# A change to a kernel

A Trainium2 kernel in Tile. Each change is traced through the code before it is run; then its result is given, and at the end why.

## The inputs

From the reference program:

~~~python
D_MODEL = 2048
BATCH = 1
SEQ = 256
DEPTH = 1
NUM_MIXERS = 2
EPS = 1e-6
ATT_HEAD_DIM = 64
ATT_Q_HEADS = D_MODEL // ATT_HEAD_DIM
ATT_KV_HEADS = ATT_Q_HEADS // 8
ATT_GROUP = ATT_Q_HEADS // ATT_KV_HEADS
WINDOW = 128
ATT_BLOCK = WINDOW
ROPE_THETA = 10000.0
QKV_WIDTH = (ATT_Q_HEADS + 2 * ATT_KV_HEADS) * ATT_HEAD_DIM
SSM_D_INNER = 2 * D_MODEL
SSM_HEAD_DIM = 64
SSM_HEADS = SSM_D_INNER // SSM_HEAD_DIM
SSM_GROUPS = 8
SSM_HEADS_PER_GROUP = SSM_HEADS // SSM_GROUPS
SSM_STATE = 128
SSM_CONV = 4
SSM_CHUNK = 256
SSM_CONV_DIM = SSM_D_INNER + 2 * SSM_GROUPS * SSM_STATE
SSM_IN_WIDTH = SSM_D_INNER + SSM_CONV_DIM + SSM_HEADS
SSM_NORM_GROUP = SSM_D_INNER // SSM_GROUPS
D_FF = -(-(8 * D_MODEL) // (3 * 256)) * 256
N_ATTN_LAYERS = (DEPTH + NUM_MIXERS - 1) // NUM_MIXERS
N_SSM_LAYERS = DEPTH // NUM_MIXERS
N_MEM = 256
GLA_HEADS = 4
GLA_DV = D_MODEL // 2
GLA_DK = GLA_DV // 2
GLA_HK = GLA_DK // GLA_HEADS
GLA_HV = GLA_DV // GLA_HEADS
GLA_GATE_RANK = 16
def setup_inputs(seed=0):
    out = dict(first_inputs(seed))
    for name, value in second_inputs(seed + 1).items():
        if name != "x":
            out[name + "_2"] = value
    return out
def setup_inputs(seed=0):
    import zlib
    import numpy as np
    out = dict(_drawn_inputs(seed))
    spreads = {}
    factors = {'mixer_norm': 8.0,
     'ffn_norm': 4.322,
     'attn_q_norm': 8.0,
     'attn_k_norm': 8.0,
     'attn_sinks': 6.657,
     'g_mix_2': 3.804,
     'b_a_2': 4.585,
     'g_gla_2': 8.0,
     'pool_scale_2': 6.435,
     'g_cross_2': 8.0,
     'g_mem_2': 8.0,
     'g_ffn_2': 17.067,
     'conv_b_2': 17.382,
     'g_final_2': 7.991}
    for name, (base, spread) in spreads.items():
        noise = np.random.default_rng([zlib.crc32(name.encode()), seed]).standard_normal(out[name].shape)
        drawn = base * np.exp(spread * noise) if base else spread * noise
        out[name] = jnp.asarray(drawn.astype(out[name].dtype))
    for name, factor in factors.items():
        out[name] = (out[name] * factor).astype(out[name].dtype)
    return out
~~~

## The kernel

This version passes the check below. Parts that the changes do not touch are left out, as marked.

~~~python
from contextlib import ExitStack
import numpy as np
import concourse.bacc as bacc
import concourse.bass as bass
import concourse.tile as tile
from concourse import mybir
from concourse.bass_utils import run_bass_kernel_spmd
F32 = mybir.dt.float32
F32R = mybir.dt.float32r
I32 = mybir.dt.int32
AF = mybir.ActivationFunctionType
ALU = mybir.AluOpType
AX = mybir.AxisListType
PSUM = bass.MemoryType.PSUM
T, D, FF = 256, 2048, 5632
EPS = 1e-6
NEG = -1.0e30
TWO_PI = 2.0 * np.pi
VEC = {}
_at = 0
for _n, _w in (("mixer_norm", 16), ("ffn_norm", 16), ("g_mix_2", 16), ("g_cross_2", 16),
               ("g_mem_2", 16), ("g_ffn_2", 16), ("g_gla_2", 8), ("pool_scale_2", 8),
# ... lines 23 to 25 left out
NVEC = _at
RAW = 4
WBUF = 5
AHEAD = 3
PARTS = ((0,), (1, 2), (3, 4), (5, 6), (7, 8), (9, 10))
SEVEN1, SEVEN2 = (1, 3), (3,)
BRANCH = ((0,), (1,), (2, 3))
LEVELS = (64, 32, 16, 8, 4, 2, 1)
def _two_pi_parts():
    parts, rest = [], TWO_PI
    for bits in (3, 9, 15, 21):
        p = np.floor(rest * 2.0 ** bits) / 2.0 ** bits
        parts.append(float(p))
        rest -= p
    parts.append(float(np.float32(rest)))
    return parts
def build(tc, x, xT, memT, mem, pos, vec, rows, g_final, consts, lmask, pool_m,
          w_qkv, w_o, w_gate, w_up1, w_dn1, w_in, w_a, w_a2, b_a, w_pool, w_br, w_out,
          w_cq, w_ckv, w_co, w_up2, w_dn2, out):
    nc = tc.nc
    with ExitStack() as ctx:
        cp = ctx.enter_context(tc.tile_pool(name="cp", bufs=1))
        wp = ctx.enter_context(tc.tile_pool(name="wp", bufs=1))
        sp = ctx.enter_context(tc.tile_pool(name="sp", bufs=1))
        ps = ctx.enter_context(tc.tile_pool(name="ps", bufs=1, space=PSUM))
        _Net(tc, nc, cp, wp, sp, ps, locals()).run()
class _Job:
    def __init__(self, gen):
        self.gen, self.wait, self.done, self.out = gen, 0, False, None
    def step(self):
        self.wait -= 1
        if self.done or self.wait > 0:
            return
        try:
            self.wait = next(self.gen)
        except StopIteration as e:
            self.done, self.out = True, e.value
class _Net:
    def __init__(self, tc, nc, cp, wp, sp, ps, a):
        self.tc, self.nc, self.cp, self.wp, self.sp, self.ps = tc, nc, cp, wp, sp, ps
# ... lines 66 to 68 left out
        self.stream = self.plan()
# ... lines 70 to 79 left out
    def nm(self, s):
        self.uid += 1
        return f"{s}{self.uid}"
    def s4(self, shape, dt=F32):
        return self.sp.tile(shape, dt, name=self.nm("s4_"), tag="s4", bufs=21)
    def s2(self, shape, dt=F32):
        return self.sp.tile(shape, dt, name=self.nm("s2_"), tag="s2", bufs=12)
    def sm(self, shape):
        return self.sp.tile(shape, F32, name=self.nm("sm"), tag="sm", bufs=24)
    def bank(self, shape=(128, 512), tag="aux"):
        return self.ps.tile(list(shape), F32, name=self.nm(tag), tag=tag,
                            bufs={"acc": 4, "aux": 3, "po": 1}[tag])
    def spawn(self, gen):
        j = _Job(gen)
        self.jobs.append(j)
        j.step()
        return j
    def tick(self):
        for j in list(self.jobs):
            j.step()
        self.jobs = [j for j in self.jobs if not j.done]
    def need(self, x):
        if isinstance(x, _Job):
            while not x.done:
                x.wait = 0
                x.step()
            return x.out
        return x
    def finish(self):
        for j in list(self.jobs):
            self.need(j)
        self.jobs = []
    @staticmethod
    def order(chunks, late):
        o = [(c, g) for c, u in enumerate(chunks) for g in range(len(u))]
        if late:
            o.sort(key=lambda z: (z[0] // 2, max(0, z[1] + 3 - len(chunks[z[0]])) if z[0] < 2 else 0))
        return o
    @staticmethod
    def units(w, n, ks=range(4)):
        return [(w, n, k) for k in ks]
    @staticmethod
    def ffn_steps():
        prev = None
        for ks in PARTS:
            for i, c in enumerate(ks):
                yield c, None, None
                if prev:
                    for n in range(4 * i // len(ks), 4 * (i + 1) // len(ks)):
                        yield None, n, prev
            prev = ks
    def plan(self):
        p, U = [], self.units
        self.seven = set()
        def add(chunks, late=False):
            p.extend(chunks[c][g] for c, g in self.order(chunks, late))
        def pair(a, b, seven):
            for g in range(len(a)):
                if g in seven:
                    self.seven.add(len(p))
                p.extend((b[g], a[g]))
        def ffn(gate, up, off, down, seven):
            for c, n, ks in self.ffn_steps():
                if n is not None:
                    add([U(down, n, ks)])
                elif c:
                    pair(U(gate, c), U(up, c + off), seven)
                else:
                    add([U(gate, c), U(up, c + off)], True)
            add([U(down, n, PARTS[-1]) for n in range(4)])
        add([U("w_qkv", n) for n in (4, 0, 1, 2, 3)])
        add([U("w_o", n) for n in range(4)], True)
        ffn("w_gate", "w_up1", 0, "w_dn1", SEVEN1)
        add([U("w_in", n) for n in (0, 1)], True)
        add([U("w_in", n) for n in (2, 3, 6, 7, 4, 5)])
        for ns in BRANCH:
            add([U("w_in", 8 + 4 * j + n) for n in ns for j in range(2)])
            add([U("w_br", n, (2 * j, 2 * j + 1)) for n in ns for j in range(2)])
        add([U("w_out", n) for n in range(4)], True)
        add([U("w_cq", n) for n in range(4)], True)
        add([U("w_ckv", 4 * j + h) for h in range(4) for j in range(2)])
        add([U("w_co", n) for n in range(4)], True)
        ffn("w_up2", "w_up2", 11, "w_dn2", SEVEN2)
        return p
    def load_ahead(self, n):
        while self.loaded < min(n, len(self.stream)):
            w, c, k = self.stream[self.loaded]
            self.nc.sync.dma_start(self.new_raw(), self.a[w][c, k])
    def new_raw(self):
        raw = self.raws[self.loaded] = self.wp.tile([128, 4, 512], F32, name=self.nm("raw"), tag="raw", bufs=RAW)
        self.loaded += 1
        return raw
    def split_ahead(self, n):
        nc = self.nc
        while self.halves < min(n, len(self.tasks)):
# ... lines 175 to 180 left out
            h = self.wp.tile([128, 2, 512], F32R, name=self.nm("wh"), tag="wh", bufs=WBUF)
            l = self.wp.tile([128, 2, 512], F32R, name=self.nm("wl"), tag="wl", bufs=WBUF)
# ... lines 183 to 193 left out
    def form(self, u, i):
        nc = self.nc
        self.load_ahead(u + 2)
        b12, b22, b11, b21 = (self.raws[u + j][:, 2 * i:2 * i + 2] for j in range(2) for i in range(2))
        if i == 2:
            nc.vector.tensor_sub(b22, b22, b12)
            nc.vector.tensor_sub(b12, b12, b11)
            nc.vector.tensor_add(b11, b11, b22)
        if i == 5:
            nc.vector.tensor_sub(b21, b21, b11)
        return (b22, b11, b21, b11, b12, b22, b21)[i]
    def task(self):
        t = self.taken
        self.taken += 1
        self.split_ahead(t + 1 + AHEAD)
        return self.parts.pop(t)
    def weights(self, key):
        u = self.used
        self.used += 1
        assert self.stream[u] == key, (u, self.stream[u], key)
        for j in range(2):
            h, l = self.task()
            for i in range(2):
                yield h[:, i], l[:, i]
    def mm(self, o, act, k, t, w, first, last):
        nc = self.nc
        s = slice(t * 128, t * 128 + 128)
        (ah, al), (h, l) = act, w
        nc.tensor.matmul(o, ah[:, k, s], h, start=first, stop=False)
        nc.tensor.matmul(o, ah[:, k, s], l, start=False, stop=False)
        nc.tensor.matmul(o, al[:, k, s], h, start=False, stop=last)
    def gemm(self, chunks, acts, late=False):
        banks = {}
        for c, g in self.order([u for u, _ in chunks], late):
            units, done = chunks[c]
            if c not in banks:
                banks[c] = [self.bank(tag="acc") for _ in range(2)]
            acts[g] = self.need(acts[g])
            end = len(units) - 1
            for k, w in enumerate(self.weights(units[g])):
                for t in range(2):
                    self.mm(banks[c][t], acts[g], k, t, w, g == 0 and k == 0, g == end and k == 3)
                if g == end and k == 3:
                    done(banks[c])
                self.tick()
    def differences(self, acts, seven):
        nc = self.nc
        out = []
        for g, z in enumerate(acts):
# ... lines 243 to 247 left out
            if g not in seven:
                h, l = (self.s2([128, 4, 128], F32R) for _ in range(2))
                nc.vector.tensor_sub(p, p, q)
                nc.scalar.copy(h, p)
                nc.vector.tensor_sub(l, p, h.bitcast(F32))
            else:
                s = self.s4([128, 8, 128])
                nc.vector.tensor_add(s[:, 0:2], q[:, 0:2], q[:, 2:4])
                nc.vector.tensor_sub(s[:, 2:4], s[:, 0:2], p[:, 0:2])
                nc.vector.tensor_sub(s[:, 4:6], p[:, 0:2], q[:, 0:2])
                nc.vector.tensor_sub(s[:, 6:8], p[:, 2:4], s[:, 2:4])
                yield 1
                h, l = (self.s4([128, 8, 128], F32R) for _ in range(2))
                nc.scalar.copy(h, s)
                nc.vector.tensor_sub(l, s, h.bitcast(F32))
            out.append((h, l))
            yield 2
        return out
    def pair(self, left, right, acts, diffs, seven):
        nc = self.nc
        add = nc.vector.tensor_add
        acts = [self.need(z) for z in acts]
        p2, p4, p5, p3 = (self.bank(tag="acc") for _ in range(4))
        used = set()
        def product(o, z, k, t, stop):
            h, l = self.task()
            for i in range(2):
                self.mm(o, z, k + i, t, (h[:, i], l[:, i]), id(o) not in used, stop and i == 1)
                used.add(id(o))
            self.tick()
        o1 = None
        for g in range(len(acts)):
            A, S = acts[g], diffs[g]
            if g not in seven:
                for units in (right, left):
                    outs = ((p2, A, 0), (p4, A, 1)) if units is left else ((p5, A, 1), (p3, S, 0))
                    for k, w in enumerate(self.weights(units[g])):
                        for o, z, t in outs:
                            self.mm(o, z, k, t, w, id(o) not in used, False)
                            used.add(id(o))
                        self.tick()
                continue
            assert self.stream[self.used:self.used + 2] == [right[g], left[g]]
            self.used += 2
            if o1 is None:
                o1, o6, o7 = self.bank(), self.bank(), self.bank(tag="po")
            end = g == seven[-1]
            product(p3, S, 6, 0, end)
            product(o1, A, 0, 0, end)
            if end:
                u, a, b, c = (self.s2([128, 512]) for _ in range(4))
                nc.scalar.copy(u, o1)
            product(p2, A, 2, 0, end)
            if end:
                add(a, p2, u)
                yield a
            product(o6, S, 2, 0, end)
            if end:
                add(u, o6, u)
            product(p5, S, 0, 0, end)
            if end:
                add(b, p5, u)
                add(b, p3, b)
                yield b
            product(o7, S, 4, 0, end)
            if end:
                add(u, o7, u)
            product(p4, A, 2, 1, end)
        add(c, p4, u)
        add(u, p5, u)
        yield c
        yield u
    def group(self):
        return (self.s4([128, 4, 256], F32R), self.s4([128, 4, 256], F32R))
    def split(self, hl, k0, src, gain=None):
        nc = self.nc
        h, l = hl
        n = src.shape[1]
        if gain is None:
            nc.scalar.copy(h[:, k0:k0 + n], src)
            nc.vector.tensor_sub(l[:, k0:k0 + n], src, h[:, k0:k0 + n].bitcast(F32))
            return
        for j in range(n):
            g = gain[:, k0 + j:k0 + j + 1]
            nc.scalar.activation(h[:, k0 + j], src[:, j], AF.Identity, bias=0.0, scale=g)
            nc.vector.scalar_tensor_tensor(l[:, k0 + j], src[:, j], g, h[:, k0 + j].bitcast(F32),
                                           op0=ALU.mult, op1=ALU.subtract)
    def gains(self, name, g):
        s = VEC[name].start + 4 * g
        return self.vec[:, s:s + 4]
    def flip(self, srcs, k):
        b = self.bank((128, 2, 256))
        for j in range(2):
            for t in range(2):
                self.nc.tensor.transpose(b[:, j, t * 128:t * 128 + 128],
                                         srcs[t][:, (k + j) * 128:(k + j) * 128 + 128], self.ident)
        return b
    def group_job(self, srcs, gain=None, wait=3):
        yield wait
        hl = self.group()
        self.split(hl, 0, self.flip(srcs, 0), gain)
        yield 1
        self.split(hl, 2, self.flip(srcs, 2), gain)
        return hl
    def scaled(self, pss, sc, dst=None):
        dst = dst or [self.s2([128, 512]) for _ in range(2)]
        for t in range(2):
            self.nc.scalar.activation(dst[t], pss[t], AF.Identity, bias=0.0, scale=sc[:, t:t + 1])
        return dst
    def sumsq(self, src, ss):
        junk = (self.s2 if src.shape[-1] <= 512 else self.s4)([128, src.shape[-1]])
        self.nc.scalar.activation(junk, src, AF.Square, accum_out=ss)
    def power(self, out, var, n):
        self.nc.gpsimd.tensor_tensor(out, var, self.mhalf[:, :n], op=ALU.pow)
    def rstd(self, ss, width):
        nc = self.nc
        n = ss.shape[1]
        v = self.sm([128, n])
        nc.vector.tensor_reduce(v, ss, axis=AX.X, op=ALU.add)
        nc.vector.tensor_scalar(v, v, 1.0 / width, EPS, op0=ALU.mult, op1=ALU.add)
        r = self.sm([128, n])
        self.power(r, v, n)
        return r
    def new_ss(self):
        self.ss = self.sp.tile([128, 2, 4], F32, name=self.nm("ss"), tag="ss", bufs=2)
    def add_x(self, n, pss, gain):
        nc = self.nc
        s = slice(n * 512, n * 512 + 512)
        xs = [self.x[:, t, s] for t in range(2)]
        for t in range(2):
            nc.vector.tensor_add(xs[t], pss[t], xs[t])
        if gain is None:
            return
        for t in range(2):
            self.sumsq(xs[t], self.ss[:, t, n:n + 1])
        self.next.append(self.spawn(self.group_job(xs, self.gains(gain, n))))
    def residual(self, w, ks, acts, gain, late=False):
        self.next = []
        if gain is not None:
            self.new_ss()
        self.gemm([(self.units(w, n, ks), lambda pss, n=n: self.add_x(n, pss, gain)) for n in range(4)],
                  acts, late=late)
        if gain is not None:
            self.xacts, self.r = self.next, self.rstd(self.ss, D)
    def run(self):
        with self.tc.manual_schedule(engines={mybir.EngineType.PE}):
            self.setup()
            self.attention()
            self.swiglu()
            self.mixer()
            self.cross()
            self.conv_ffn()
    def setup(self):
        nc, a, cp = self.nc, self.a, self.cp
        self.vec = cp.tile([128, NVEC], F32, name="vec")
        nc.sync.dma_start(self.vec[:, 0:16], a["vec"][:, 0:16])
        self.con = cp.tile([128, 4, 128], F32, name="con")
# ... lines 405 to 407 left out
        self.mhalf = cp.tile([128, 16], F32, name="mhalf")
        nc.vector.memset(self.mhalf, -0.5)
        nc.scalar.copy(self.sm([128, 16]), self.mhalf)
        self.rows = cp.tile([128, 192], F32, name="rows")
        self.x = cp.tile([128, 2, D], F32, name="x")
        self.xacts = []
# ... lines 414 to 424 left out
    def load_flipped(self, raws, src):
        for j in range(2):
            self.nc.sync.dma_start(raws[j], src[:, 2 * j:2 * j + 2])
    def input_job(self, raws, gain, g, wait):
        if wait:
            yield wait
        hl = self.group()
        for i, raw in enumerate(raws):
            self.split(hl, 2 * i, raw, self.gains(gain, g))
        return hl
    def setup_job(self):
        nc, a, cp = self.nc, self.a, self.cp
        posi = cp.tile([128, 2], I32, name="posi")
# ... lines 438 to 456 left out
    def rope_tables(self, posi):
        nc, cp = self.nc, self.cp
        posf = cp.tile([128, 2], F32, name="posf")
# ... lines 460 to 462 left out
        self.nsink = cp.tile([128, 32], F32, name="nsink")
        nc.vector.tensor_scalar(self.nsink, self.sink, -1.0, None, op0=ALU.mult)
        ang = cp.tile([128, 2, 32], F32, name="ang")
# ... lines 466 to 468 left out
        k = cp.tile([128, 2, 64], F32, name="rk")
        r = cp.tile([128, 2, 64], F32, name="rr")
# ... lines 471 to 487 left out
        for i, g in enumerate((gq, gk)):
            t1 = cp.tile([128, 2, 64], F32, name=f"t1_{i}")
            t2 = cp.tile([128, 2, 64], F32, name=f"t2_{i}")
# ... lines 491 to 495 left out
            self.rope.append((t1, t2))
    def norm_rope(self, srcs, heads, ts, table, scale, outs, split=False):
        with self.tc.high_priority(offset=40):
            self.rotated(srcs, heads, ts, table, scale, outs, split)
    def rotated(self, srcs, heads, ts, table, scale, outs, split):
        nc = self.nc
        rss = []
# ... lines 503 to 528 left out
        def on_kv(pss):
            self.kv = self.spawn(self.kv_job(pss))
# ... lines 531 to 547 left out
        kT = self.s4([128, 4, 256])
# ... lines 549 to 555 left out
    def attn_job(self, g, qs):
# ... lines 557 to 562 left out
        kT, v = self.need(self.kv)
        qT = self.s4([128, 4, 256])
# ... lines 565 to 596 left out
        def totals(t):
            es = self.sm([128, 8])
            nc.vector.tensor_add(es, nm[t], self.sink[:, 8 * g:8 * g + 8])
            nc.scalar.activation(es, es, AF.Exp)
            nc.vector.tensor_add(den[t], den[t], es)
            nc.vector.reciprocal(den[t], den[t])
        def flipped(t, s):
            nb, hp = t + 1, 4 // (t + 1)
            b = self.bank((128, hp, nb, 128))
            for i in range(hp):
                for j in range(nb):
                    nc.tensor.transpose(b[:, i, j], s[:, i, j * 128:j * 128 + 128], self.ident)
            pt = self.s2([128, hp, nb, 128])
            nc.scalar.copy(pt, b)
            return pt
        def weighted(po, t, h0, pt):
            nb, hp = t + 1, 4 // (t + 1)
            for i in range(hp):
                for j in range(nb):
                    nc.tensor.matmul(po[:, h0 + i], pt[:, i, j], v[:, j, g * 64:g * 64 + 64],
                                     start=j == 0, stop=j == nb - 1)
        def rows(po, t):
            o = self.s2([128, 512])
            nc.vector.tensor_tensor(o.rearrange("p (h d) -> p h d", d=64), po,
                                    den[t].unsqueeze(2).to_broadcast([128, 8, 64]), op=ALU.mult)
            return o
# ... lines 623 to 634 left out
        po = self.bank((128, 8, 64), "po")
# ... lines 636 to 639 left out
        po, prev = None, None
# ... lines 641 to 650 left out
        o.append(rows(po, 1))
        hl = yield from self.group_job(o, wait=2)
        return hl
    def swiglu(self):
        nc, a = self.nc, self.a
        r, xacts = self.r, self.xacts
        def up(c):
            silu, hid = [], []
            def on_gate(G):
                for t in range(2):
                    silu.append(self.s2([128, 512]))
                    nc.scalar.activation(silu[t], G[t], AF.Silu, scale=r[:, t:t + 1])
            def on_up(U):
                for t in range(2):
                    nc.vector.scalar_tensor_tensor(silu[t], U[t], r[:, t:t + 1], silu[t],
                                                   op0=ALU.mult, op1=ALU.mult)
                hid.append(self.spawn(self.group_job(silu, wait=3 if c == 0 else 8)))
            if c == 0:
                self.gemm([(self.units(w, c), f) for w, f in (("w_gate", on_gate), ("w_up1", on_up))],
# ... lines 670 to 673 left out
            U = []
# ... lines 675 to 683 left out
    def ffn(self, up, w, last):
        hid = {}
        for c, n, ks in self.ffn_steps():
            if n is None:
                hid[c] = up(c)
                continue
            self.gemm([(self.units(w, n, ks), lambda pss: self.add_x(n, pss, None))], [hid[k] for k in ks])
            if n == 3:
                for k in ks:
                    del hid[k]
        last(w, PARTS[-1], [hid.pop(k) for k in PARTS[-1]])
    def mixer(self):
        nc = self.nc
        xacts, r = self.xacts, self.r
        rq = self.sm([128, 2])
        nc.vector.tensor_scalar(rq, r, 128.0 ** -0.5, None, op0=ALU.mult)
        def proj(c, done):
            return (self.units("w_in", c), done)
        def head_job(pss, sc):
            rows = self.scaled(pss, sc)
            yield 4
            dst = self.s4([128, 2, 4, 128])
            for t in range(2):
                b = self.bank((128, 4, 128))
                for h in range(4):
                    nc.tensor.transpose(b[:, h], rows[t][:, h * 128:h * 128 + 128], self.ident)
                nc.scalar.copy(dst[:, t], b)
                yield 1
            return dst
        qk = []
        self.gemm([proj(0, lambda p: qk.append(self.spawn(head_job(p, rq)))),
                   proj(1, lambda p: qk.append(self.spawn(head_job(p, r))))], xacts, late=True)
        gla = self.spawn(self.gla_job(xacts, r, qk))
        v, pacts, sr, gacts = [], [], [], []
        def on_v(p):
            t = self.s4([128, 2, 512])
            self.scaled(p, r, [t[:, i] for i in range(2)])
            v.append(t)
        def on_r(p):
            t = self.s4([128, 2, 512])
            for i in range(2):
                nc.scalar.activation(t[:, i], p[i], AF.Sigmoid, scale=r[:, i:i + 1])
                nc.vector.scalar_tensor_tensor(t[:, i], p[i], r[:, i:i + 1], t[:, i], op0=ALU.mult, op1=ALU.mult)
            sr.append(t)
            gacts.append(self.spawn(self.gla_out_job(len(sr) - 1, gla, v, t)))
        self.gemm([proj(2 + c, on_v) for c in range(2)], xacts)
        self.gemm([proj(6 + c, lambda p, c=c: pacts.append(self.spawn(self.pool_job(c, p, r)))) for c in range(2)],
                  xacts)
        self.gemm([proj(4 + c, on_r) for c in range(2)], xacts)
        macts, gates = [], {}
        def on_gate(p, n, j):
            for t in range(2):
                s = gates[n, j, t] = self.s2([128, 512])
                nc.scalar.activation(s, p[t], AF.Sigmoid, scale=r[:, t:t + 1])
        def on_branch(p, n, j):
            for t in range(2):
                nc.vector.tensor_mul(gates[n, j, t], p[t], gates[n, j, t])
                if j == 1:
                    nc.vector.tensor_add(gates[n, 0, t], gates[n, 0, t], gates[n, 1, t])
            if j == 1:
                macts.append(self.spawn(self.group_job([gates[n, 0, t] for t in range(2)])))
        for ns in BRANCH:
            self.gemm([proj(8 + 4 * j + n, lambda p, n=n, j=j: on_gate(p, n, j))
                       for n in ns for j in range(2)], xacts)
            for n in ns:
                for j, acts in enumerate((gacts, pacts)):
                    self.gemm([(self.units("w_br", n, (2 * j, 2 * j + 1)),
                                lambda p, n=n, j=j: on_branch(p, n, j))], acts)
        self.residual("w_out", range(4), macts, "g_cross_2", late=True)
    def gla_job(self, xacts, r, qk):
        nc, a, cp = self.nc, self.a, self.cp
# ... lines 755 to 767 left out
        pa = self.bank((32, 256))
        for k in range(16):
            for i, z in enumerate(self.need(xacts[k // 4])):
                nc.tensor.matmul(pa, whl[:, k], z[:, k % 4], start=k + i == 0, stop=k + i == 16)
            if k % 4 == 3:
                yield 1
        aT = self.s2([32, 256])
        nc.vector.tensor_copy(aT, pa)
        yield 1
        bT = self.s4([128, 2, 4, 128])
        z, e = self.s4([128, 2, 512]), self.s4([128, 2, 512])
        for t in range(2):
            pz = self.bank()
            nc.tensor.matmul(pz, aT[:, t * 128:t * 128 + 128], wa2, start=True, stop=True)
            nc.vector.scalar_tensor_tensor(z[:, t], pz, r[:, t:t + 1], ba, op0=ALU.mult, op1=ALU.add)
        nc.scalar.activation(e, z, AF.Abs)
        nc.scalar.activation(e, e, AF.Exp, scale=-1.0)
        nc.scalar.activation(e, e, AF.Ln, bias=1.0)
        nc.vector.scalar_tensor_tensor(z, z, 0.0, e, op0=ALU.min, op1=ALU.subtract)
        yield 9
        for t in range(2):
            b = self.bank((128, 4, 128))
            for h in range(4):
                nc.tensor.matmul(b[:, h], z[:, t, h * 128:h * 128 + 128], self.tri, start=True, stop=True)
            nc.scalar.copy(bT[:, t], b)
            yield 1
        qT, kT = (self.need(z) for z in qk)
        AT = self.s4([128, 2, 4, 128])
        nc.gpsimd.memset(AT, 0.0)
        IG = 1.0 / 16
# ... lines 798 to 810 left out
        def cross(t, li, L, m):
            right = lambda z: z.rearrange("p h (n s l) -> p h n s l", s=2, l=L)[:, :, :, 1]
            b = self.bank((128, 4, 64))
            bv, mv = b.rearrange("p h (n l) -> p h n l", l=L), right(m)
            for h in range(4):
                nc.tensor.matmul(bv[:, h], m[:, h], mv[:, h], start=True, stop=True)
            mask = right(lm[:, li:li + 1]).to_broadcast([128, 4, 64 // L, L])
            nc.vector.copy_predicated(right(AT[:, t]), mask, bv)
        def products(x, y):
            b = self.bank((128, 4, 128))
            for h in range(4):
                nc.tensor.matmul(b[:, h], x[:, h], y[:, h], start=True, stop=True)
            return b
# ... lines 824 to 835 left out
        nc.scalar.activation(e, e, AF.Exp, scale=-IG)
# ... lines 837 to 846 left out
    def gla_out_job(self, c, gla, v, sr):
        nc = self.nc
        yield 2
        AT, AX1 = self.need(gla)
        og = []
        for t in range(2):
            b = self.bank((128, 2, 256))
            ss = self.sm([128, 2])
            for i in range(2):
                h = 2 * c + i
                vs = slice(i * 256, i * 256 + 256)
                if t == 1:
                    nc.tensor.matmul(b[:, i], AX1[:, h], v[c][:, 0, vs], start=True, stop=False)
                nc.tensor.matmul(b[:, i], AT[:, t, h], v[c][:, t, vs], start=t == 0, stop=True)
            for i in range(2):
                self.sumsq(b[:, i], ss[:, i:i + 1])
            nc.vector.tensor_scalar(ss, ss, 1.0 / 256, EPS, op0=ALU.mult, op1=ALU.add)
            ro = self.sm([128, 2])
            self.power(ro, ss, 2)
            o = self.s2([128, 512])
            for i in range(2):
                vs = slice(i * 256, i * 256 + 256)
                nc.vector.scalar_tensor_tensor(o[:, vs], b[:, i], ro[:, i:i + 1], sr[:, t, vs],
                                               op0=ALU.mult, op1=ALU.mult)
            og.append(o)
            yield 1
        hl = yield from self.group_job(og, self.gains("g_gla_2", c))
        return hl
    def pool_job(self, c, pss, r):
        nc, a = self.nc, self.a
        p = self.s4([128, 2, 512])
        self.scaled(pss, r, [p[:, t] for t in range(2)])
        pm = self.s4([128, 2, 2, 256])
        nc.sync.dma_start(pm, a["pool_m"][c])
        wpl = self.s4([128, 2, 2, 256])
        nc.sync.dma_start(wpl, a["w_pool"][c])
        yield 6
        pooled = self.s4([128, 2, 2, 256])
        for g in range(2):
            b = self.bank((128, 2, 256))
            for ct in range(2):
                cs = slice(g * 256 + ct * 128, g * 256 + ct * 128 + 128)
                nc.tensor.matmul(b[:, ct], p[:, 0, cs], pm[:, g, 0], start=True, stop=False)
                nc.tensor.matmul(b[:, ct, 128:256], p[:, 1, cs], pm[:, g, 1, 128:256], start=False, stop=True)
            nc.scalar.copy(pooled[:, g], b)
            yield 1 + g
        hl = self.group()
        for g in range(2):
            b = self.bank((128, 2, 256))
            for dt in range(2):
                for ct in range(2):
                    nc.tensor.matmul(b[:, dt], wpl[:, g, ct, dt * 128:dt * 128 + 128], pooled[:, g, ct],
                                     start=ct == 0, stop=ct == 1)
            self.split(hl, 2 * g, b, self.gains("pool_scale_2", c))
            yield 1
        return hl
    def cross(self):
        nc, a = self.nc, self.a
        r, xacts = self.r, self.xacts
        rq = self.sm([128, 2])
        nc.vector.tensor_scalar(rq, r, 512.0 ** -0.5, None, op0=ALU.mult)
        ss = self.sm([128, 2, 4])
        macts, qT, oacts, kT = [], [], [], []
        def memory():
            yield 16
            for g in range(4):
                raws = [self.s2([128, 2, 256]) for _ in range(2)]
                self.load_flipped(raws, a["memT"][g])
                macts.append(self.spawn(self.input_job(raws, "g_mem_2", g, 4)))
                yield 6
            for t in range(2):
                raws = [self.s2([128, 512]) for _ in range(4)]
                for i, raw in enumerate(raws):
                    nc.sync.dma_start(raw, a["mem"][0, t * 128:t * 128 + 128, i * 512:i * 512 + 512])
                yield 4
                for i, raw in enumerate(raws):
                    nc.scalar.activation(raw, raw, AF.Square, accum_out=ss[:, t, i:i + 1])
                yield 1
            return self.rstd(ss, D)
        rm = self.spawn(memory())
        self.gemm([(self.units("w_cq", n),
                    lambda p: qT.append(self.spawn(self.group_job(self.scaled(p, rq))))) for n in range(4)], xacts, late=True)
        rm = self.need(rm)
        def on_k(p):
            kT.append(self.spawn(self.group_job(self.scaled(p, rm))))
        def on_v(p):
            hl = self.s4([128, 2, 512], F32R), self.s4([128, 2, 512], F32R)
            for t in range(2):
                h = hl[0][:, t]
                nc.scalar.activation(h, p[t], AF.Identity, bias=0.0, scale=rm[:, t:t + 1])
                nc.vector.scalar_tensor_tensor(hl[1][:, t], p[t], rm[:, t:t + 1], h.bitcast(F32),
                                               op0=ALU.mult, op1=ALU.subtract)
            h = len(oacts)
            oacts.append(self.spawn(self.cross_job(qT[h], kT[h], hl)))
        self.gemm([(self.units("w_ckv", 4 * j + h), f)
                   for h in range(4) for j, f in enumerate((on_k, on_v))], macts)
        self.residual("w_co", range(4), oacts, "g_ffn_2", late=True)
    def cross_job(self, qT, kT, v):
        nc = self.nc
        qT, kT = self.need(qT), self.need(kT)
        S = self.bank((128, 2, 256))
        for t in range(2):
            for k in range(4):
                self.mm(S[:, t], qT, k, t, [z[:, k] for z in kT], k == 0, k == 3)
            yield 1
        mx, den = self.sm([128, 2]), self.sm([128, 2])
        nc.vector.tensor_reduce(mx, S, axis=AX.X, op=ALU.max, negate=True)
        p = self.s2([128, 2, 256])
        for t in range(2):
            nc.scalar.activation(p[:, t], S[:, t], AF.Exp, bias=mx[:, t:t + 1], accum_out=den[:, t:t + 1])
        nc.vector.reciprocal(den, den)
        for t in range(2):
            nc.vector.tensor_scalar(p[:, t], p[:, t], den[:, t:t + 1], None, op0=ALU.mult)
        yield 3
        b = self.bank((128, 2, 256))
        for m in range(2):
            for t in range(2):
                nc.tensor.transpose(b[:, m, t * 128:t * 128 + 128], p[:, t, m * 128:m * 128 + 128], self.ident)
        pt = self.s2([128, 2, 256], F32R), self.s2([128, 2, 256], F32R)
        self.split(pt, 0, b)
        yield 2
        hl = self.group()
        for k in (0, 2):
            b = self.bank((128, 2, 256))
            for j in range(2):
                for m in range(2):
                    self.mm(b[:, j], v, m, k + j, [z[:, m] for z in pt], m == 0, m == 1)
            self.split(hl, k, b)
            yield 1
        return hl
    def conv_ffn(self):
        nc, a = self.nc, self.a
        xacts, r, vec = self.xacts, self.r, self.vec
        def conv(rows, c, k):
            b = self.flip(rows, k)
            y = self.s2([128, 2, 256])
            for j in range(2):
                f = 4 * c + k + j
                w0, w1, w2, bb = (vec[:, VEC[n].start + f:VEC[n].start + f + 1]
                                  for n in ("cw0", "cw1", "cw2", "conv_b_2"))
                nc.scalar.activation(y[:, j], b[:, j], AF.Identity, bias=bb, scale=w2)
                nc.vector.scalar_tensor_tensor(y[:, j, 1:256], b[:, j, 0:255], w1, y[:, j, 1:256],
                                               op0=ALU.mult, op1=ALU.add)
                nc.vector.scalar_tensor_tensor(y[:, j, 2:256], b[:, j, 0:254], w0, y[:, j, 2:256],
                                               op0=ALU.mult, op1=ALU.add)
            return y
        def conv_job(c, rows):
            yield 3 if c == 0 else 8
            hl = self.group()
            for k in (0, 2):
                yg = conv(rows[0], c, k)
                nc.scalar.activation(yg, yg, AF.Silu)
                yield 1
                yv = conv(rows[1], c + 11, k)
                nc.vector.tensor_mul(yg, yg, yv)
                self.split(hl, k, yg)
                yield 1
            return hl
        diffs = []
        def up(c):
            rows, hid = [], []
            def on_gate(p):
                rows.append(self.scaled(p, r))
            def on_val(p):
                rows.append(self.scaled(p, r))
                hid.append(self.spawn(conv_job(c, rows)))
            self.gemm([(self.units("w_up2", c + 11 * j), f)
                       for j, f in enumerate((on_gate, on_val))], xacts, late=True)
            return hid[0]
        def up7(c):
            if c == 0:
                hid = up(c)
                diffs.append(self.spawn(self.differences(xacts, SEVEN2)))
                return hid
            diffs[0] = self.need(diffs[0])
            rows = [[], []]
            for i, z in enumerate(self.pair(self.units("w_up2", c), self.units("w_up2", c + 11),
                                            xacts, diffs[0], SEVEN2)):
                nc.scalar.activation(z, z, AF.Identity, bias=0.0, scale=r[:, i // 2:i // 2 + 1])
                rows[i % 2].append(z)
            return self.spawn(conv_job(c, rows))
        def last(*z):
            diffs.clear()
            xacts.clear()
            self.final(*z)
        self.ffn(up7, "w_dn2", last)
    def final(self, w, ks, acts):
        nc, a = self.nc, self.a
        gf = [self.s4([128, 1024]) for _ in range(2)]
# ... lines 1036 to 1038 left out
        def add(n, t, ps):
            s = slice(n * 512, n * 512 + 512)
            xs = self.x[:, t, s]
            nc.vector.tensor_add(xs, ps, xs)
            self.sumsq(xs, self.ss[:, t, n:n + 1])
            if n < 3:
                nc.vector.tensor_mul(xs, xs, gf[n // 2][:, (n % 2) * 512:(n % 2) * 512 + 512])
        self.gemm([(self.units(w, n, ks), lambda pss, n=n: [add(n, t, pss[t]) for t in range(2)])
                   for n in range(3)], acts)
        acts = [self.need(z) for z in acts]
# ... lines 1049 to 1067 left out
def _units(w):
    K, N = w.shape
    return np.ascontiguousarray(w.reshape(K // 512, 4, 128, N // 512, 512).transpose(3, 0, 2, 1, 4))
def _cols(v):
    return v.reshape(-1, 128).T
def _flip(x):
    return np.ascontiguousarray(x.T.reshape(4, 4, 128, 256).transpose(0, 2, 1, 3))
# ... lines 1075 to 1120 left out
def kernel(**inputs):
    host = {n: np.ascontiguousarray(v) for n, v in arrays({n: np.asarray(v) for n, v in inputs.items()}).items()}
    nc = bacc.Bacc("TRN2", target_bir_lowering=False, num_devices=1)
    args = {n: nc.dram_tensor(f"in_{n}", v.shape, mybir.dt.from_np(v.dtype), kind="ExternalInput").ap()
            for n, v in host.items()}
    out = nc.dram_tensor("out_0", (1, T, D), F32, kind="ExternalOutput").ap()
    with tile.TileContext(nc) as tc:
        build(tc, out=out, **args)
    r = run_bass_kernel_spmd(nc, [{f"in_{n}": v for n, v in host.items()}], core_ids=[0])
    return r.results[0]["out_0"]
~~~

## The check

Each version is built for the chip and then run in the instruction-level simulator with its race detector on. The run must end, and the outputs must be finite and agree with the reference within bounds. A version can fail by a data race, a semaphore race, a deadlock, NaN or inf, wrong values, a read of memory that it has not written, or a refusal by the build. The simulator fills memory that was never written with NaN and refuses most reads of bytes that still belong to an earlier tile. Tile gives a tile its slot at its first write; tiles of one tag take their slots in the order in which the code first writes them, while other ready work may be reordered; a deadlock over slots is found when the kernel is built.

## Change 1, to the kernel above

~~~diff
--- before.py
+++ after.py
@@ -150,14 +150,17 @@
         add([U("w_qkv", n) for n in (4, 0, 1, 2, 3)])
         add([U("w_o", n) for n in range(4)], True)
         ffn("w_gate", "w_up1", 0, "w_dn1", SEVEN1)
-        add([U("w_in", n) for n in (0, 1)], True)
-        add([U("w_in", n) for n in (2, 3, 6, 7, 4, 5)])
+        for n in (0, 2, 6, 4):
+            pair(U("w_in", n), U("w_in", n + 1), (3,))
         for ns in BRANCH:
-            add([U("w_in", 8 + 4 * j + n) for n in ns for j in range(2)])
+            for n in ns:
+                pair(U("w_in", 8 + n), U("w_in", 12 + n), (3,))
             add([U("w_br", n, (2 * j, 2 * j + 1)) for n in ns for j in range(2)])
         add([U("w_out", n) for n in range(4)], True)
-        add([U("w_cq", n) for n in range(4)], True)
-        add([U("w_ckv", 4 * j + h) for h in range(4) for j in range(2)])
+        for n in (0, 2):
+            pair(U("w_cq", n), U("w_cq", n + 1), (3,))
+        for h in range(4):
+            pair(U("w_ckv", h), U("w_ckv", 4 + h), (3,))
         add([U("w_co", n) for n in range(4)], True)
         ffn("w_up2", "w_up2", 11, "w_dn2", SEVEN2)
         return p
@@ -251,18 +254,74 @@
                 nc.scalar.copy(h, p)
                 nc.vector.tensor_sub(l, p, h.bitcast(F32))
             else:
-                s = self.s4([128, 8, 128])
-                nc.vector.tensor_add(s[:, 0:2], q[:, 0:2], q[:, 2:4])
-                nc.vector.tensor_sub(s[:, 2:4], s[:, 0:2], p[:, 0:2])
-                nc.vector.tensor_sub(s[:, 4:6], p[:, 0:2], q[:, 0:2])
-                nc.vector.tensor_sub(s[:, 6:8], p[:, 2:4], s[:, 2:4])
-                yield 1
-                h, l = (self.s4([128, 8, 128], F32R) for _ in range(2))
-                nc.scalar.copy(h, s)
-                nc.vector.tensor_sub(l, s, h.bitcast(F32))
+                h, l = yield from self.four_sums(p, q)
             out.append((h, l))
             yield 2
         return out
+    def four_sums(self, p, q):
+        nc = self.nc
+        s = self.s4([128, 8, 128])
+        nc.vector.tensor_add(s[:, 0:2], q[:, 0:2], q[:, 2:4])
+        nc.vector.tensor_sub(s[:, 2:4], s[:, 0:2], p[:, 0:2])
+        nc.vector.tensor_sub(s[:, 4:6], p[:, 0:2], q[:, 0:2])
+        nc.vector.tensor_sub(s[:, 6:8], p[:, 2:4], s[:, 2:4])
+        yield 1
+        h, l = (self.s4([128, 8, 128], F32R) for _ in range(2))
+        nc.scalar.copy(h, s)
+        nc.vector.tensor_sub(l, s, h.bitcast(F32))
+        return h, l
+    def sums_job(self, acts):
+        while len(acts) < 4 or not isinstance(acts[3], tuple) and not acts[3].done:
+            yield 2
+        h, l = self.need(acts[3])
+        f = self.s4([128, 4, 256])
+        self.nc.vector.tensor_add(f, h.bitcast(F32), l.bitcast(F32))
+        yield 2
+        return (yield from self.four_sums(f[:, :, 0:128], f[:, :, 128:256]))
+    def pair8(self, left, right, acts, sums):
+        nc = self.nc
+        add = nc.vector.tensor_add
+        c11, c21, c22, c12 = (self.bank(tag="acc") for _ in range(4))
+        for g in range(3):
+            acts[g] = z = self.need(acts[g])
+            for units, outs in ((right, (c12, c22)), (left, (c11, c21))):
+                for k, w in enumerate(self.weights(units[g])):
+                    for t in range(2):
+                        self.mm(outs[t], z, k, t, w, g == 0 and k == 0, g == 2 and k == 3 and outs[t] is c22)
+                    self.tick()
+        acts[3] = A = self.need(acts[3])
+        S = self.need(sums)
+        assert self.stream[self.used:self.used + 2] == [right[3], left[3]]
+        self.used += 2
+        def product(o, z, k, t, own=False):
+            h, l = self.task()
+            for i in range(2):
+                self.mm(o, z, k + i, t, (h[:, i], l[:, i]), own and i == 0, i == 1)
+        o1, o6, o7, o5 = (self.bank(tag=z) for z in ("aux", "aux", "aux", "po"))
+        u, a, b, c = (self.s2([128, 512]) for _ in range(4))
+        product(c12, S, 6, 0)
+        product(o1, A, 0, 0, True)
+        nc.scalar.copy(u, o1)
+        product(c11, A, 2, 0)
+        add(a, c11, u)
+        yield a
+        product(o6, S, 2, 0, True)
+        add(u, o6, u)
+        product(o5, S, 0, 0, True)
+        add(b, o5, u)
+        add(b, c12, b)
+        yield b
+        product(o7, S, 4, 0, True)
+        add(u, o7, u)
+        product(c21, A, 2, 1)
+        add(c, c21, u)
+        yield c
+        add(u, o5, u)
+        add(u, c22, u)
+        yield u
+    def pairs8(self, left, right, acts, sums):
+        o = list(self.pair8(left, right, acts, sums))
+        return o[0::2], o[1::2]
     def pair(self, left, right, acts, diffs, seven):
         nc = self.nc
         add = nc.vector.tensor_add
@@ -697,8 +756,9 @@
         xacts, r = self.xacts, self.r
         rq = self.sm([128, 2])
         nc.vector.tensor_scalar(rq, r, 128.0 ** -0.5, None, op0=ALU.mult)
-        def proj(c, done):
-            return (self.units("w_in", c), done)
+        sums = self.spawn(self.sums_job(xacts))
+        def proj(c, d=1):
+            return self.pairs8(self.units("w_in", c), self.units("w_in", c + d), xacts, sums)
         def head_job(pss, sc):
             rows = self.scaled(pss, sc)
             yield 4
@@ -708,11 +768,10 @@
                 for h in range(4):
                     nc.tensor.transpose(b[:, h], rows[t][:, h * 128:h * 128 + 128], self.ident)
                 nc.scalar.copy(dst[:, t], b)
+                del b
                 yield 1
             return dst
-        qk = []
-        self.gemm([proj(0, lambda p: qk.append(self.spawn(head_job(p, rq)))),
-                   proj(1, lambda p: qk.append(self.spawn(head_job(p, r))))], xacts, late=True)
+        qk = [self.spawn(head_job(p, z)) for p, z in zip(proj(0), (rq, r))]
         gla = self.spawn(self.gla_job(xacts, r, qk))
         v, pacts, sr, gacts = [], [], [], []
         def on_v(p):
@@ -726,15 +785,17 @@
                 nc.vector.scalar_tensor_tensor(t[:, i], p[i], r[:, i:i + 1], t[:, i], op0=ALU.mult, op1=ALU.mult)
             sr.append(t)
             gacts.append(self.spawn(self.gla_out_job(len(sr) - 1, gla, v, t)))
-        self.gemm([proj(2 + c, on_v) for c in range(2)], xacts)
-        self.gemm([proj(6 + c, lambda p, c=c: pacts.append(self.spawn(self.pool_job(c, p, r)))) for c in range(2)],
-                  xacts)
-        self.gemm([proj(4 + c, on_r) for c in range(2)], xacts)
+        for p in proj(2):
+            on_v(p)
+        for c, p in enumerate(proj(6)):
+            pacts.append(self.spawn(self.pool_job(c, p, r)))
+        for p in proj(4):
+            on_r(p)
         macts, gates = [], {}
         def on_gate(p, n, j):
             for t in range(2):
-                s = gates[n, j, t] = self.s2([128, 512])
-                nc.scalar.activation(s, p[t], AF.Sigmoid, scale=r[:, t:t + 1])
+                gates[n, j, t] = p[t]
+                nc.scalar.activation(p[t], p[t], AF.Sigmoid, scale=r[:, t:t + 1])
         def on_branch(p, n, j):
             for t in range(2):
                 nc.vector.tensor_mul(gates[n, j, t], p[t], gates[n, j, t])
@@ -743,8 +804,9 @@
             if j == 1:
                 macts.append(self.spawn(self.group_job([gates[n, 0, t] for t in range(2)])))
         for ns in BRANCH:
-            self.gemm([proj(8 + 4 * j + n, lambda p, n=n, j=j: on_gate(p, n, j))
-                       for n in ns for j in range(2)], xacts)
+            for n in ns:
+                for j, p in enumerate(proj(8 + n, 4)):
+                    on_gate(p, n, j)
             for n in ns:
                 for j, acts in enumerate((gacts, pacts)):
                     self.gemm([(self.units("w_br", n, (2 * j, 2 * j + 1)),
@@ -773,6 +835,7 @@
                 yield 1
         aT = self.s2([32, 256])
         nc.vector.tensor_copy(aT, pa)
+        del pa
         yield 1
         bT = self.s4([128, 2, 4, 128])
         z, e = self.s4([128, 2, 512]), self.s4([128, 2, 512])
@@ -780,6 +843,7 @@
             pz = self.bank()
             nc.tensor.matmul(pz, aT[:, t * 128:t * 128 + 128], wa2, start=True, stop=True)
             nc.vector.scalar_tensor_tensor(z[:, t], pz, r[:, t:t + 1], ba, op0=ALU.mult, op1=ALU.add)
+            del pz
         nc.scalar.activation(e, z, AF.Abs)
         nc.scalar.activation(e, e, AF.Exp, scale=-1.0)
         nc.scalar.activation(e, e, AF.Ln, bias=1.0)
@@ -790,6 +854,7 @@
             for h in range(4):
                 nc.tensor.matmul(b[:, h], z[:, t, h * 128:h * 128 + 128], self.tri, start=True, stop=True)
             nc.scalar.copy(bT[:, t], b)
+            del b
             yield 1
         qT, kT = (self.need(z) for z in qk)
         AT = self.s4([128, 2, 4, 128])
@@ -869,6 +934,7 @@
                 nc.vector.scalar_tensor_tensor(o[:, vs], b[:, i], ro[:, i:i + 1], sr[:, t, vs],
                                                op0=ALU.mult, op1=ALU.mult)
             og.append(o)
+            del b
             yield 1
         hl = yield from self.group_job(og, self.gains("g_gla_2", c))
         return hl
@@ -889,6 +955,7 @@
                 nc.tensor.matmul(b[:, ct], p[:, 0, cs], pm[:, g, 0], start=True, stop=False)
                 nc.tensor.matmul(b[:, ct, 128:256], p[:, 1, cs], pm[:, g, 1, 128:256], start=False, stop=True)
             nc.scalar.copy(pooled[:, g], b)
+            del b
             yield 1 + g
         hl = self.group()
         for g in range(2):
@@ -898,6 +965,7 @@
                     nc.tensor.matmul(b[:, dt], wpl[:, g, ct, dt * 128:dt * 128 + 128], pooled[:, g, ct],
                                      start=ct == 0, stop=ct == 1)
             self.split(hl, 2 * g, b, self.gains("pool_scale_2", c))
+            del b
             yield 1
         return hl
     def cross(self):
@@ -924,11 +992,14 @@
                 yield 1
             return self.rstd(ss, D)
         rm = self.spawn(memory())
-        self.gemm([(self.units("w_cq", n),
-                    lambda p: qT.append(self.spawn(self.group_job(self.scaled(p, rq))))) for n in range(4)], xacts, late=True)
+        sums = self.spawn(self.sums_job(xacts))
+        for n in (0, 2):
+            for p in self.pairs8(self.units("w_cq", n), self.units("w_cq", n + 1), xacts, sums):
+                qT.append(self.spawn(self.group_job(self.scaled(p, rq, p))))
+        sums = self.spawn(self.sums_job(macts))
         rm = self.need(rm)
         def on_k(p):
-            kT.append(self.spawn(self.group_job(self.scaled(p, rm))))
+            kT.append(self.spawn(self.group_job(self.scaled(p, rm, p))))
         def on_v(p):
             hl = self.s4([128, 2, 512], F32R), self.s4([128, 2, 512], F32R)
             for t in range(2):
@@ -938,8 +1009,11 @@
                                                op0=ALU.mult, op1=ALU.subtract)
             h = len(oacts)
             oacts.append(self.spawn(self.cross_job(qT[h], kT[h], hl)))
-        self.gemm([(self.units("w_ckv", 4 * j + h), f)
-                   for h in range(4) for j, f in enumerate((on_k, on_v))], macts)
+        for h in range(4):
+            k, v = self.pairs8(self.units("w_ckv", h), self.units("w_ckv", 4 + h), macts, sums)
+            on_k(k)
+            on_v(v)
+        del k, v, sums
         self.residual("w_co", range(4), oacts, "g_ffn_2", late=True)
     def cross_job(self, qT, kT, v):
         nc = self.nc
@@ -948,7 +1022,6 @@
         for t in range(2):
             for k in range(4):
                 self.mm(S[:, t], qT, k, t, [z[:, k] for z in kT], k == 0, k == 3)
-            yield 1
         mx, den = self.sm([128, 2]), self.sm([128, 2])
         nc.vector.tensor_reduce(mx, S, axis=AX.X, op=ALU.max, negate=True)
         p = self.s2([128, 2, 256])
@@ -957,6 +1030,7 @@
         nc.vector.reciprocal(den, den)
         for t in range(2):
             nc.vector.tensor_scalar(p[:, t], p[:, t], den[:, t:t + 1], None, op0=ALU.mult)
+        del S
         yield 3
         b = self.bank((128, 2, 256))
         for m in range(2):
@@ -964,6 +1038,7 @@
                 nc.tensor.transpose(b[:, m, t * 128:t * 128 + 128], p[:, t, m * 128:m * 128 + 128], self.ident)
         pt = self.s2([128, 2, 256], F32R), self.s2([128, 2, 256], F32R)
         self.split(pt, 0, b)
+        del b
         yield 2
         hl = self.group()
         for k in (0, 2):
@@ -972,6 +1047,7 @@
                 for m in range(2):
                     self.mm(b[:, j], v, m, k + j, [z[:, m] for z in pt], m == 0, m == 1)
             self.split(hl, k, b)
+            del b
             yield 1
         return hl
     def conv_ffn(self):
~~~

### Trace

**Step 1. The hunks in order.**
- `plan`: `w_in`, `w_cq`, `w_ckv` become `pair(..., (3,))`, right unit before left, with group 3 marked in `self.seven`.
- `differences`: its seven branch moves into `four_sums` (three `s4` tiles).
- `sums_job`: a new `s4` tile `f`, then `four_sums`; two `s4` tiles are returned.
- `pair8`/`pairs8`: four `acc` banks, three `aux`, one `po`, four `s2` tiles; they return (left, right).
- `mixer`: `proj` goes through `pairs8`; `on_gate` works in place on the `s2` results.
- `head_job`, `gla_job`, `gla_out_job`, `pool_job`, `cross_job`: `del` of bank names; one `yield 1` dropped in `cross_job`.
- `cross`: `w_cq` and `w_ckv` through `pairs8`; two `sums_job`s; scaling in place.
- No `bufs` value changes: `s4` stays 21, `s2` 12, `aux` 3, `po` 1, `acc` 4.

**Step 2. Stream order.** Does the order of use match `plan`? `pair` does `p.extend((b[g], a[g]))`, right then left. `pair8` loops `(right, ...)`, `(left, ...)` and asserts `[right[3], left[3]]`. The mixer calls `proj(0)`, `proj(2)`, `proj(6)`, `proj(4)`, equal to `(0, 2, 6, 4)`; gates use 8+n with 12+n; `w_cq` and `w_ckv` match too. This closes. How `split_ahead` and `__init__` build tasks is left out, but `form` and the order of seven products are those `pair` uses.

**Step 3. Algebra.** `form` gives B22, B11, B21, then T2 = B11+B22-B12, T1 = B12-B11, T3 = B22-B12, and finally B21-T2. `four_sums` gives S1 at 0:2, S2 at 2:4, S3 at 4:6, S4 at 6:8.
- `a` = `c11` + P1, where `c11` has gained A12·B21: left, token half 0.
- `u` = P1+P6. `b` = `u`+P5+`c12`, with S4·B22 inside `c12`: right, half 0.
- `u` += P7. `c` = `c21`+`u`, with A22·(B21-T2) inside `c21`: left, half 1.
- The last `u` adds P5 and `c22`: right, half 1.

`o[0::2]` is therefore left and `o[1::2]` right. Correct.

**Step 4. Accumulation flags.** `c11`, `c12`, `c21` start at `g == 0 and k == 0` in all three-matmul sets and continue in `product` with `own=False`; `c22` ends at g 2, k 3. The `o` banks start with `own and i == 0`. The Trainium skill's PSUM page says the first matmul of a group clears the written bits over its bank; each group here has its own bank. Closed.

**Step 5. Can `sums_job` spin for ever under `need`?** It loops while `acts[3]` is an unfinished job. `pair8` runs `acts[3] = A = self.need(acts[3])` on the same list before `self.need(sums)`, so the entry is a tuple by then. For `macts`, `self.need(rm)` has appended all four jobs first. Closed.

**Step 6. PSUM banks.** In group 3, `o1` dies at `nc.scalar.copy(u, o1)`, `o6` at `add(u, o6, u)`, before the next `aux` write. One free `aux` slot suffices, and `product` runs no tick. `o5` in `po` is last read by `add(u, o5, u)`. Closed.

**Step 7. `s2` in place.** `pair8` writes u, a, b, c. In `cross`, the second `w_cq` pair has four of these plus at most four `raws` of `memory`; the first pair's four were flipped in the 24 ticks of groups 0 to 2. That is within 12.

**Step 8. `s4` in the mixer.** Before: `xacts` 8, `gacts` 4, `pacts` 4, and two of `macts` 4, total 20. Now the sums' `h`, `l` add 2, total 22 when `macts[1]` is written during `proj(10, 4)`. Is this a deadlock? Only the write of that `l` stalls. PE has already transposed and no PE instruction before `w_out` reads it. The two stalled splits hold two `aux` banks, and step 6 needs only one. PE reaches group 0 of `proj(11, 4)`, the last use of `xacts[0]`, and two slots come free. This is a stall, not a cycle. The pool jobs make a similar transient, though parts of `gla_job` are left out, so its exact total cannot be formed.

**Step 9. `s4` in `w_cq`.** At tick 38 (second pair, group 1) `xacts[0]` is past its last use: `xacts` 6, sums 2, `qT` 4, `macts` 8, total 20. Fits.

**Step 10. `s4` in `w_ckv`, first trip, h = 0.** After `pairs8`, which tiles still have later reads?
- `qT`: four `group_job` results, two tiles each: 8. All four are needed, by `cross_job` 0 to 3.
- `macts`: four groups, two tiles each: 8. Trips h = 1, 2, 3 read all of them, `macts[3]` through `A`.
- sums: `h`, `l` from `four_sums`: 2. Trips 1 to 3 read `S`.

That is 18; `f` and `s` are dead. `on_k(k)` spawns a `group_job` that stops at `yield wait`. `on_v(v)` allocates `hl = self.s4(...), self.s4(...)` and writes both: 20. It then spawns `cross_job`, whose first step runs `qT, kT = self.need(qT), self.need(kT)`. That forces `kT`'s `group_job`: `self.group()` gives two more, `h` the 21st and `l` the 22nd.

**Step 11. Can the 22nd slot come free as in step 8?** `l` of `kT[0]` is first written in `split` by `tensor_sub`. `cross_job` next issues `self.mm(S[:, t], qT, k, t, [z[:, k] for z in kT], ...)`, whose second matmul reads that `l`. PE is under `manual_schedule`, so its code order holds.
- `qT[0]` is released only after these S matmuls.
- `v` is released only after the later weighted products.
- `kT`'s own `h` is read by the same S matmuls.
- `macts`, the sums and `qT[1..3]` are read by PE work behind them.

Every holder waits on the stalled matmul, which waits on `l`, which waits on a holder. Reordering ready work on other engines cannot help. The earlier version had no sums: 8+8+2+2 = 20, under 21, which agrees with its passing.

**Step 12. Remaining places.** The `del` statements change no access; the removed `yield 1` brings S's matmuls together. The algebra, flags and stream order are sound.

**Step 13. Forecast.** The one certain fault is the `s4` tag: 22 tiles live at once against 21 slots at the first `cross_job`, with PE in fixed order and no holder able to finish. The scheduler meets this cycle while building, before any value is computed. The forecast is a deadlock over slots.

Verdict before the run: it deadlocks (chance of passing: 6 in 100).

### Result

The version deadlocked.

~~~text
DeadlockException: Deadlock detected!
Tile wh2618_13303 (needed by I-13305, InstTensorCopy from kernel.py::187) is waiting for a slot of tag 'wh' of pool 'wp' (bufs=5); all of that tag's slots are held by wh2589_13160, wh2591_13172, wh2594_13185, wh2610_13260, wh2613_13278.
Tile s4_2599_13207 (needed by I-13214, InstTensorTensor from kernel.py::387) is waiting for a slot of tag 's4' of pool 'sp' (bufs=21); all of that tag's slots are held by s4_2407_12299, s4_2408_12300, s4_2447_12468, s4_2448_12469, s4_2451_12488, s4_2452_12489, s4_2454_12497, s4_2455_12498, s4_2466_12564, s4_2467_12565, s4_2478_12630, s4_2479_12631, s4_2537_12891, s4_2538_12892, s4_2540_12900, s4_2541_12901, s4_2543_12909, s4_2544_12910, s4_2596_13200, s4_2597_13201, s4_2598_13206.
Tile raw2620_13307 (needed by I-13308, InstDMACopy from kernel.py::170) is waiting for a slot of tag 'raw' of pool 'wp' (bufs=4); all of that tag's slots are held by raw2587_13149, raw2588_13151, raw2593_13176, raw2612_13264.
If the tiles on a line above must be live at the same time, raise bufs= for their tag or give some of them another tag.
  line 1203, in kernel: with tile.TileContext(nc) as tc:
~~~

## Trying a fix

Step 10 found this fault and step 11 its cycle. The `s4` line (bufs=21) names `s4_2599_13207`, the 22nd tile, needed by I-13214; its 21 holders include `s4_2598`, `kT`'s `h`. The repair must keep two tiles off the peak: `v`'s split can wait until the S matmuls.

~~~diff
--- before.py
+++ after.py
@@ -1002,12 +1002,6 @@
             kT.append(self.spawn(self.group_job(self.scaled(p, rm, p))))
         def on_v(p):
-            hl = self.s4([128, 2, 512], F32R), self.s4([128, 2, 512], F32R)
-            for t in range(2):
-                h = hl[0][:, t]
-                nc.scalar.activation(h, p[t], AF.Identity, bias=0.0, scale=rm[:, t:t + 1])
-                nc.vector.scalar_tensor_tensor(hl[1][:, t], p[t], rm[:, t:t + 1], h.bitcast(F32),
-                                               op0=ALU.mult, op1=ALU.subtract)
             h = len(oacts)
-            oacts.append(self.spawn(self.cross_job(qT[h], kT[h], hl)))
+            oacts.append(self.spawn(self.cross_job(qT[h], kT[h], p, rm)))
         for h in range(4):
             k, v = self.pairs8(self.units("w_ckv", h), self.units("w_ckv", 4 + h), macts, sums)
@@ -1016,5 +1010,5 @@
         del k, v, sums
         self.residual("w_co", range(4), oacts, "g_ffn_2", late=True)
-    def cross_job(self, qT, kT, v):
+    def cross_job(self, qT, kT, rows, rm):
         nc = self.nc
         qT, kT = self.need(qT), self.need(kT)
@@ -1032,4 +1026,11 @@
             nc.vector.tensor_scalar(p[:, t], p[:, t], den[:, t:t + 1], None, op0=ALU.mult)
         del S
+        v = self.s4([128, 2, 512], F32R), self.s4([128, 2, 512], F32R)
+        for t in range(2):
+            h = v[0][:, t]
+            nc.scalar.activation(h, rows[t], AF.Identity, bias=0.0, scale=rm[:, t:t + 1])
+            nc.vector.scalar_tensor_tensor(v[1][:, t], rows[t], rm[:, t:t + 1], h.bitcast(F32),
+                                           op0=ALU.mult, op1=ALU.subtract)
+        del rows
         yield 3
         b = self.bank((128, 2, 256))
~~~

At S the `s4` count becomes 8 + 8 + 2 + 2 = 20. `v` then takes slots that `qT[h]` and `kT[h]` leave, and `hl` makes 6 + 8 + 2 + 2 + 2 = 20; each later trip trades two `qT` tiles for two of `oacts`. The raw `v` rows stay in `s2` a little longer, beside the two `k` rows and `p`, well under 12. Values are unchanged. The remaining risk is a fault that the build had not reached. Chance of passing: 85 in 100.

The patched version passed the check.

The run confirms that the count now fits at build and that the values hold; the patched version was not run on a chip. The patch cures the fault. It gives up part of `v`'s split running ahead of the S matmuls. "must keep two tiles off the peak" is too strong: 22 against 21 needs one. Nor must `v` wait for both slots: with 20 held, its first tile can take the free one.

## Why change 1 failed

The deciding rule, from the account of Tile given under the check and from the message, is that a tile needs a free slot at its first write. Waiting cures a shortage only if some holder's last use can run without the stalled tile. Here none can, because `manual_schedule` keeps PE in code order and every holder still has a read at or behind the matmul that needs the tile. The earlier kernel kept no sums through the `w_ckv` trips, so its peak there stayed one below `bufs`.

On a chip. The build stops while the instructions are being ordered, so no program exists and nothing reaches a chip.

The trace in hindsight. Step 10 decided it, and step 11 gave the needed second half, that no holder can end before the stalled matmul. Step 8 also counted 22, in the mixer, and called it a stall. The patched version leaves the mixer as it was and builds, so that doubt is settled for the build; the exact total of the pool jobs' transient rests on left-out lines of `gla_job`. The patched version keeps the algebra and stream order of steps 2 and 3. How `split_ahead` builds tasks stayed unseen.

To carry over. When a change keeps an extra operand alive through a loop, add up each tag's live tiles wherever a tile of that tag is first written, above all in the first trip, where the inputs of all later trips are still held. If the total exceeds `bufs`, check whether any holder's last use can run without the stalled tile. On an engine held in code order, that use must come before the first instruction that needs the stalled tile.
